# A change to a kernel

A Trainium2 kernel in raw Bass. Each change is traced through the code before it is run; then its result is given, and at the end why.

## The inputs

From the reference program:

~~~python
D_MODEL = 1024
BATCH = 1
SEQ = 512
DEPTH = 1
MEM_LEN = 256
CONV_W = 512
CONV_WIDTH = 3
ATT_HEADS = 8
ATT_DH = 64
ATT_W = ATT_HEADS * ATT_DH
MOBA_BLOCK = 256
MOBA_TOPK = 3
Q_CHUNK = 16
MEM_HEADS = 4
MEM_DH = 128
MEM_W = MEM_HEADS * MEM_DH
NUM_BUCKETS = 32
MAX_EXACT = NUM_BUCKETS // 2
MAX_DISTANCE = 1024
D_FF = 2816
FFN_CONV_WIDTH = 3
N_BRANCHES = 3
RMS_EPS = 1e-6
NEG = -1e30
IN_SPLITS = [CONV_W, CONV_W, CONV_W, ATT_W, ATT_W, ATT_W, MEM_W, D_MODEL, D_MODEL, D_MODEL]
IN_COLS = sum(IN_SPLITS)
IN_OFFSETS = list(np.cumsum(IN_SPLITS)[:-1])
HG_HEADS = 4
HG_DK = 128
HG_DV = 128
HG_WIDTH = HG_HEADS * HG_DV
SA_HEADS = 4
SA_DH = 64
SA_WIDTH = SA_HEADS * SA_DH
MEM_DH_2 = 64
MEM_WIDTH = MEM_HEADS * MEM_DH_2
MIX_WIDTH = HG_WIDTH + SA_WIDTH + MEM_WIDTH
IDX_HEADS = 8
IDX_DH = 64
TOPK_MAX = 256
N_MEM = 256
D_FF_2 = -(-8 * D_MODEL // (3 * 256)) * 256
CHUNK = 64
Q_BLOCK = 128
EPS = 1e-6
IN_WIDTH = sum(IN_SIZES)
f32 = jnp.float32
def setup_inputs(seed=0):
    out = dict(first_inputs(seed))
    for name, value in second_inputs(seed + 1).items():
        if name != "x":
            out[name + "_2"] = value
    return out
def setup_inputs(seed=0):
    import zlib
    import numpy as np
    out = dict(_drawn_inputs(seed))
    spreads = {}
    factors = {'g_mem': 7.573,
     'b_gate': 8.0,
     'ffn_conv_b': 5.857,
     'norm_mix_2': 6.531,
     'norm_mem_2': 41.967,
     'norm_ffn_2': 16.492,
     'hg_out_gain_2': 21.643,
     'sa_q_gain_2': 141.559,
     'sa_k_gain_2': 97.483,
     'mem_q_gain_2': 37.76,
     'mem_k_gain_2': 46.289}
    for name, (base, spread) in spreads.items():
        noise = np.random.default_rng([zlib.crc32(name.encode()), seed]).standard_normal(out[name].shape)
        drawn = base * np.exp(spread * noise) if base else spread * noise
        out[name] = __import__('jax').numpy.asarray(drawn.astype(out[name].dtype))
    for name, factor in factors.items():
        out[name] = (out[name] * factor).astype(out[name].dtype)
    return out
~~~

## The kernel

This version passes the check below. Parts that the changes do not touch are left out, as marked.

~~~python
import math
from contextlib import ExitStack
import numpy as np
import concourse.bass as bass
from concourse import mybir
F32 = mybir.dt.float32
F32R = mybir.dt.float32r
U8 = mybir.dt.uint8
ACT = mybir.ActivationFunctionType
ALU = mybir.AluOpType
AX = mybir.AxisListType
P = 128
D = 1024
KT = D // P
S = 512
TT = S // P
M = 256
MT = M // P
SLOT = 2048
COLS = SLOT // KT
DFF = 2816
FT = DFF // P
HEADS, DH = 8, 64
MHEADS, MDH = 4, 128
NB, NB_EXACT, NB_DIST = 32, 16, 1024
HG, HDK = 4, 128
# ... lines 27 to 32 left out
LEVELS = 7
VEC = {}
# ... lines 35 to 46 left out
FIRST = {}
_at = 0
for _name, _n in LOADS:
    FIRST[_name] = _at
    _at += _n
NLOADS = _at
UNITS = ([("mem", h, i, M) for h in range(MHEADS) for i in range(TT)]
         + [("att", h, i, P * (i + 1)) for h in range(HEADS) for i in range(TT)]
         + [("mem_2", h, i, M) for h in range(SAH) for i in range(TT)]
# ... lines 56 to 58 left out
S_BANKS, S_BANKS_2, T_BANK, O_BANK, TAIL_BANK = (4, 5, 0, 1), (4, 5, 0), 6, 7, 1
MIX_MEM, MIX_HG, MIX_SA = 0, 256, 768
TAIL = 18
NORM_HG = TAIL + 10
# ... lines 63 to 68 stand in the diff
        ("mem_2", KT), ("x_2", KT), ("turn_mix", KT), ("ffn_2", KT)]
LOW_END = {}
_at = 0
for _name, _n in LOWS:
# ... lines 73 to 76 left out
class Slot:
    def __init__(self, bank, before, ready, load, per=0, ready_per=0):
        self.bank, self.before, self.ready, self.load = bank, before, ready, load
        self.per, self.ready_per = per, ready_per
def plan_banks():
    used, told = [0] * 8, [0] * 8
    slot = {}
    def use(key, bank, load=None):
        if load is None:
            told[bank] += 1
        slot[key] = Slot(bank, used[bank], told[bank] if load is None else load + 1, load)
        used[bank] += 1
    def tiles(name, n, banks=(0, 1, 2, 3), first=None, per=1):
        for t in range(n):
            last = first is not None and t % per == per - 1
            use((name, t), banks[t % len(banks)], first + t // per if last else None)
# ... lines 93 to 142 left out
    tiles("mem_kv_2", 4, first=FIRST["mem_kv_2"], per=2)
    together("iq", FIRST["iq"])
    norm("x_2")
    tiles("ik", 1)
    use(("iwT", 0), 1, FIRST["idx"])
    use(("iw", 0), 2)
    tiles("turn_km", 2, (4, 5))
    for w in range(len(IDX)):
# ... lines 151 to 164 stand in the diff
    tiles("turn_kd", TT - 1, (TAIL_BANK,))
    tiles("state", TT - 1, (TAIL_BANK,))
    tiles("o_hg", TT, (TAIL_BANK,))
    tiles("turn_mix", KT)
    tiles("w_out_2", KT, first=FIRST["w_out_2"], per=2)
# ... lines 170 to 174 left out
class Chain:
    def __init__(self, engine, sem):
        self.engine, self.sem, self.n, self.add = engine, sem, 0, 0
    def __call__(self, ins):
        ins.then_inc(self.sem, 1)
        self.n += 1
        self.engine.wait_ge(self.sem, self.n + self.add)
    def enter(self, i, per):
        self.start, self.per, self.add = self.n, per, i * per
# ... lines 184 to 186 left out
        self.add = 0
def build(nc, A, out):
    slot = plan_banks()
    ctx = ExitStack()
    with ctx:
        base = (nc.sbuf_base + 63) // 64 * 64
        K = 1024
        def at(name, offset, shape, dt=F32):
            return nc.alloc_sbuf_tensor_at(name, [P, *shape], dt, offset=base + offset)
        x = at("x", 0, [KT, S])
        h_hi = at("h_hi", 16 * K, [KT, S], F32R)
        h_lo = at("h_lo", 32 * K, [KT, S], F32R)
# ... lines 199 to 208 left out
        ident = at("ident", small + 2816, [P])
# ... lines 210 to 212 left out
        AR = small + 4352
# ... lines 214 to 250 left out
        abs_z = at("abs_z", AR + 16 * K, [HG * S])
        km_tok = at("km_tok", AR + 24 * K, [MT, M])
        km_sq = at("km_sq", AR + 40 * K, [MT, M])
        kmT = [at("kmT_even", AR + 26 * K, [2, M]), at("kmT_odd", AR + 24 * K, [2, M])]
        vm = at("vm", AR + 28 * K, [MT, M])
        masks = at("masks", AR + 30 * K, [LEVELS + 1, P], U8)
        masks_in = at("masks_in", AR + 48 * K, [LEVELS + 1, P], mybir.dt.int32)
        causal = at("causal", AR + 31 * K, [P])
        iw = at("iw", AR + 31 * K + 512, [TT, IDXH])
        e_last = at("e_last", AR + 31 * K + 640, [HG, TT])
        iq = at("iq", AR + 32 * K, [4, S])
        v_hg = at("v_hg", AR + 32 * K, [TT, S])
# ... lines 263 to 269 stand in the diff
        sqT = at("sqT", AR + 56 * K, [2, S])
        skT = [at("skT_even", AR + 60 * K, [2, S]), at("skT_odd", AR + 16 * K, [2, S])]
        mqT = at("mqT", AR + 64 * K, [2, S])
        sv = at("sv", AR + 68 * K, [TT, M])
        lf = at("lf", AR + 72 * K, [HG * S])
# ... lines 275 to 282 stand in the diff
        mo_hi = at("mo_hi", AR + 16 * K, [KT, S], F32R)
        mo_lo = at("mo_lo", AR + 72 * K, [KT, S], F32R)
        aT = at("aT", 96 * K, [HG, TT * P])
        row_2 = [at(f"row_2{s}", AR + (72 + 2 * s) * K, [S]) for s in range(NLP)]
        pT_2 = [at(f"pT_2{s}", AR + (46 + 50 * s) * K, [TT, P]) for s in range(2)]
        assert base + AR + 98 * K <= nc.sbuf_usable_end, (base, AR, nc.sbuf_usable_end)
        bank = [ctx.enter_context(nc.psum_tensor(f"bank{b}", [P, 512], F32)) for b in range(8)]
        def sem(name):
            return ctx.enter_context(nc.semaphore(name))
# ... lines 292 to 300 left out
        set_up = sem("set_up")
# ... lines 302 to 321 left out
        relu_used = sem("relu_used")
        heads_sq = sem("heads_sq")
        heads_ms = sem("heads_ms")
        heads_norm = sem("heads_norm")
# ... lines 326 to 333 stand in the diff
        half_rms = sem("half_rms")
        gate_half, gate_done, hg_scaled = sem("gate_half"), sem("gate_done"), sem("hg_scaled")
        block = ctx.enter_context(nc.Block())
        def vcol(name, j):
            return vec[:, VEC[name] + j:VEC[name] + j + 1]
        def turn(key, i=None):
            return slot[key].before if i is None else slot[key].before + slot[key].per * i
        def completion(key, i=None):
# ... lines 342 to 344 left out
        def B(key):
            return bank[slot[key].bank]
        @block.sync
        def _(sp):
            def load(n):
                sp.dma_start(raw[n % 2][:, :], A["weights"][n, :, :]).then_inc(raw_full[n % 2], 16)
            def stream(first, last):
# ... lines 352 to 361 left out
                if (last - first) % 2:
                    sp.wait_ge(lo_ready, last - 2)
                    load(last - 1)
            def toeplitz(pair):
                if pair >= 2:
                    sp.wait_ge(neg_max, UNIT0["att"] + 2 * TT * (pair - 1))
                src = A["bias_scratch"]
# ... lines 369 to 377 left out
            sp.dma_start(ident[:, :], A["ident"]).then_inc(const_in, 16)
# ... lines 379 to 395 left out
            sp.dma_start(masks_in[:, :, :], A["masks"]).then_inc(mask_in, 16)
# ... lines 397 to 403 left out
        def _(pool):
            nc.gpsimd.memset(ones[:, :], 1.0).then_inc(set_up, 1)
            pool.wait_ge(set_up, 1)
            nc.gpsimd.memset(relb[NB:NB + 1, :], NEG).then_inc(set_up, 1)
            pool.wait_ge(set_up, 2)
# ... lines 409 to 413 left out
            nc.gpsimd.memset(k_odd[1][0:64, :, :], 0.0).then_inc(padded, 1)
            pool.wait_ge(padded, 3)
            pool.wait_ge(mask_in, 32)
            nc.gpsimd.tensor_copy(masks[:, :, :], masks_in[:, :, :]).then_inc(set_up, 1)
# ... lines 418 to 428 stand in the diff
            pool.wait_ge(padded, 5)
            pool.wait_ge(*completion(("turn_km", 1)))
            nc.gpsimd.memset(kmT[1][0:64, :, :], 0.0).then_inc(padded, 1)
            pool.wait_ge(padded, 6)
# ... lines 433 to 449 stand in the diff
            n = {"sq": 0, "heads": 0, "x": 0}
            def ready(key, i=None):
                act.wait_ge(*completion(key, i))
            def frees(key, ins):
                ins.then_inc(bank_free[slot[key].bank], 1)
            def round_w(m, i=None, per=0):
                if i is None:
                    if m >= NLOADS:
                        return
                    act.wait_ge(raw_full[m % 2], 16 * (m // 2 + 1))
                    if m >= 2:
                        act.wait_ge(w_used, m - 1)
                else:
                    act.wait_ge(raw_full[m % 2], 16 * (m // 2 + 1) + 8 * per * i)
                    act.wait_ge(w_used, m - 1 + per * i)
                nc.scalar.activation(w_hi[m % 2][:, :], raw[m % 2][:, :], ACT.Copy).then_inc(hi_ready, 1)
            def squares(src):
                if n["sq"] >= 2:
                    act.wait_ge(summed, n["sq"] - 1)
                nc.scalar.activation(square[n["sq"] % 2][:, 0:src.shape[-1]], src, ACT.Square).then_inc(squared, 1)
# ... lines 470 to 475 left out
            def raised(hi, src, gain, j):
                nc.scalar.activation(hi, src, ACT.Copy, scale=vcol(gain, j)).then_inc(rounded, 1)
# ... lines 478 to 481 left out
            def tokens_out(name, dst, first=0, count=TT):
                for t in range(first, first + count):
                    ready((name, t))
                    frees((name, t), nc.scalar.activation(dst(t), B((name, t))[:, 0:COLS], ACT.Copy,
                                                          scale=st[:, 5, t % TT:t % TT + 1]))
            def turned(name, tiles, dst, scale=1.0):
                for j in tiles:
                    ready((name, j))
                    nc.scalar.activation(dst(j), B((name, j))[:, :], ACT.Copy, scale=scale).then_inc(rounded, 1)
            def attention(kind, count, between=None):
                rb, tb = (row, pT) if kind in ("mem", "att") else (row_2, pT_2)
                for s in range(count + LAG):
                    if s < count:
# ... lines 495 to 497 left out
                        src = rb[w % NLP][:, 0:keys]
                        if UNITS[w][0] in ("mem", "mem_2"):
                            src = B(("S", w))[:, 0:keys]
                            if w >= NLP:
                                ready(("T", w - NLP))
                        nc.scalar.activation(rb[w % NLP][:, 0:keys], src, ACT.Exp, bias=mx[:, w % 8, 1:2],
                                             scale=MDH ** -0.5 if kind == "mem" else 1.0,
# ... lines 505 to 516 left out
            def head_squares(src, dst):
                nc.scalar.activation(dst, src, ACT.Square).then_inc(heads_sq, 1)
# ... lines 519 to 521 left out
            def wait_own(key):
                act.wait_ge(bank_free[slot[key].bank], turn(key) + 1)
# ... lines 524 to 544 left out
            for m in range(2):
                for t in (2 * m, 2 * m + 1):
                    ready(("mem_v", t))
                    frees(("mem_v", t), nc.scalar.activation(mv[:, t % 2, m * COLS:(m + 1) * COLS],
                                                             B(("mem_v", t))[:, 0:COLS], ACT.Copy,
                                                             scale=st[:, 5, 8 + t % 2:9 + t % 2]))
# ... lines 551 to 608 left out
            def up_turn(name, i=None):
                it = 0 if i is None else i + 1
                for m in range(2):
# ... lines 612 to 615 left out
                    for c in (2 * m, 2 * m + 1):
# ... lines 617 to 621 left out
                        nc.scalar.activation(y[c][:, :], tap[c % 2][:, :], ACT.Identity,
                                             bias=vec[:, bass.ds(j + VEC["ffn_conv_b"], 1)],
                                             scale=vec[:, bass.ds(j + (VEC["ffn_conv_w"] + 2 * 2 * FT), 1)]
# ... lines 625 to 658 left out
            for t in range(4):
                ready(("mem_kv_2", t))
                dst = km_tok if t < 2 else vm
                frees(("mem_kv_2", t), nc.scalar.activation(dst[:, t % 2, :], B(("mem_kv_2", t))[:, 0:M], ACT.Copy,
                                                            scale=st[:, 5, 10 + t % 2:11 + t % 2]))
# ... lines 664 to 675 left out
            for t in range(TT):
                ins = nc.scalar.activation(iw[:, t, :], B(("iw", 0))[:, t * IDXH:(t + 1) * IDXH], ACT.Copy,
                                           scale=st[:, 5, 4 + t:5 + t])
            frees(("iw", 0), ins)
            round_w(FIRST["hf"])
            for odd in range(2):
                rows_ = slice(64 * odd, 64 * odd + 64)
                for f in range(2):
                    ready(("turn_km", f))
                    ins = nc.scalar.activation(kmT[odd][rows_, f, :], B(("turn_km", f))[rows_, 0:M], ACT.Copy,
                                               scale=vcol("mem_k_gain", 0)[rows_, :])
# ... lines 687 to 694 left out
            def turned_heads(name, dst, gain):
                for f in range(2):
                    ready((name, f))
                    if name == "turn_sk":
                        nc.scalar.activation(dst[0][0:64, f, :], B((name, f))[0:64, :], ACT.Copy,
                                             scale=vcol(gain, 0)[0:64, :])
                        frees((name, f), nc.scalar.activation(dst[1][64:P, f, :], B((name, f))[64:P, :], ACT.Copy,
                                                              scale=vcol(gain, 0)[64:P, :]))
                        continue
                    frees((name, f), nc.scalar.activation(dst[:, f, :], B((name, f))[:, :], ACT.Copy,
                                                              scale=vcol(gain, 0)))
            round_w(FIRST["hf"] + 1)
            for m in range(2):
# ... lines 708 to 715 stand in the diff
            nc.scalar.activation(abs_z[:, :], abs_z[:, :], ACT.Ln, bias=1.0).then_inc(log_ready, 1)
            for m in range(2):
                round_w(FIRST["hq"] + m + 2)
                for t in (2 * m, 2 * m + 1):
                    wait_own(("hq", t))
# ... lines 721 to 757 stand in the diff
                    t = s // 2 - 9
                    if t == 0:
                        act.wait_ge(half_rms, 1)
                    ready(("hg", t))
                    half_ = st[:, 5, 12 + t % TT:13 + t % TT]
                    nc.scalar.activation(g_tok[t // TT][:, t % TT, :],
                                         B(("hg", t))[:, 0:COLS], ACT.Copy, scale=half_)
                    if t >= 2:
# ... lines 766 to 772 stand in the diff
                    ready(("turn_kd", c))
                    frees(("turn_kd", c), nc.scalar.activation(kT[:, c, :, :], B(("turn_kd", c))[:, :]
                                                               .rearrange("p (h d) -> p h d", d=HDK), ACT.Copy))
                if TAIL + 6 <= s < TAIL + 10:
                    c = s - TAIL - 6
                    ready(("o_hg", c))
                    if c >= 2:
                        act.wait_ge(summed, n["sq"] - 1)
                    nc.scalar.activation(hg_sq[c % 2][:, :], B(("o_hg", c))[:, :], ACT.Square).then_inc(squared, 1)
                    n["sq"] += 1
                    frees(("o_hg", c), nc.scalar.activation(mix[:, c, MIX_HG:MIX_SA], B(("o_hg", c))[:, :], ACT.Copy))
# ... lines 784 to 820 left out
        def _(dve):
            link = Chain(dve, dve_step)
            n = {"sum": 0, "root": 0, "low": 0, "heads": 0}
            def ready(key, i=None):
                dve.wait_ge(*completion(key, i))
            def frees(key, ins):
                ins.then_inc(bank_free[slot[key].bank], 1)
            def wait_free(key, i=None):
                dve.wait_ge(bank_free[slot[key].bank], turn(key, i) + 1)
            def split_w(m, i=None, per=0):
                if i is None and m >= NLOADS:
                    return
                dve.wait_ge(hi_ready, m + 1 if i is None else m + 1 + per * i)
                nc.vector.tensor_tensor(w_lo[m % 2][:, :], raw[m % 2][:, :], w_hi[m % 2][:, :].bitcast(F32),
                                        ALU.subtract).then_inc(lo_ready, 1)
# ... lines 836 to 843 left out
            def add_squares(first, tokens=S, into=None):
                into = ssq if into is None else into
                src = square[n["sum"] % 2][:, 0:tokens]
                dve.wait_ge(squared, n["sum"] + 1)
                if first:
                    nc.vector.tensor_copy(into[:, 0:tokens], src).then_inc(summed, 1)
                else:
                    dve.wait_ge(summed, n["sum"])
                    nc.vector.tensor_tensor(into[:, 0:tokens], into[:, 0:tokens], src, ALU.add).then_inc(summed, 1)
# ... lines 853 to 880 left out
            def low_part(lo, src, hi, key=None):
                n["low"] += 1
                dve.wait_ge(rounded, n["low"])
                nc.vector.tensor_tensor(lo, src, hi.bitcast(F32), ALU.subtract).then_inc(split, 1)
                if key is not None:
                    dve.wait_ge(split, n["low"])
                    dve.sem_inc(bank_free[slot[key].bank], 1)
            def low_gained(lo, src, gain, hi, j):
                n["low"] += 1
                dve.wait_ge(rounded, n["low"])
                nc.vector.scalar_tensor_tensor(out=lo, in0=src, scalar=vcol(gain, j), in1=hi.bitcast(F32),
                                               op0=ALU.mult, op1=ALU.subtract).then_inc(split, 1)
            def residual(name, src, gain, next_gain, tiles, between=None):
                spread = B(("spread", name))[:, :]
                ready(("spread", name))
                for j in tiles:
# ... lines 897 to 903 left out
                    nc.vector.tensor_tensor(x[:, j, :], x[:, j, :], src(j), ALU.add).then_inc(x_ready, 1)
# ... lines 905 to 944 left out
                            frees(("S", w), nc.vector.tensor_tensor_reduce(
                                out=rb[w % NLP][:, 0:keys], in0=S_, in1=bias_of(h, i), scale=1.0, scalar=-3e38,
                                op0=ALU.add, op1=ALU.max, accum_out=mx[:, w % 8, 0:1]))
# ... lines 948 to 1044 left out
            with dve.Fori(0, 3) as i:
                link.enter(i, 8)
                for half in range(2):
                    for m in range(3):
                        split_w(FIRST["branch"] + 3 * half + m + 1, i, 6)
                        for t in range(2 * m, 2 * m + 2) if m < 2 else ():
                            dve.wait_ge(merge_add, 1 + 4 * half + t + 8 * i)
                            ready(("branch", 8 * half + t), i)
                            normal("branch", 8 * half + t, gate[:, t, :])
                    for t in range(4):
                        c = 8 * half + 4 + t
                        dve.wait_ge(gated, 4 * half + t + 1 + 8 * i)
# ... lines 1057 to 1059 left out
                        dve.sem_inc(bank_free[4 + t], 1)
                        dve.wait_ge(merge_add, 4 + 4 * half + t + 8 * i)
                        nc.vector.tensor_tensor(merged[:, 4 * half + t, :], merged[:, 4 * half + t, :],
                                                part[t % 2][:, :], ALU.add).then_inc(merge_add, 1)
# ... lines 1064 to 1079 left out
            def up_turn(name, i=None):
                it = 0 if i is None else i + 1
                for m in range(2):
# ... lines 1083 to 1089 left out
                    for c in (2 * m, 2 * m + 1):
# ... lines 1091 to 1097 left out
                        nc.vector.scalar_tensor_tensor(
                            out=y[c][:, 2:], in0=tap[c % 2][:, 0:S - 2], scalar=vec[:, bass.ds(2 * it + col, 1)],
                            in1=y[c][:, 2:], op0=ALU.mult, op1=ALU.add).then_inc(conv_done, 1)
# ... lines 1101 to 1139 left out
            def head_norm(src, sq, tokens):
                width = tokens // P * SAH
                n["heads"] += 1
                dve.wait_ge(heads_sq, n["heads"])
                heads = lambda a: a[:, :, :].rearrange("p t (h d) -> p (t h) d", d=64)
                link(nc.vector.tensor_reduce(st[:, 0, 0:width], heads(sq), AX.X, ALU.add))
                link(nc.vector.tensor_scalar(st[:, 0, 0:width], st[:, 0, 0:width], 1.0 / 64, EPS, ALU.mult, ALU.add))
                dve.sem_inc(heads_ms, 1)
                inverse_root(width)
                nc.vector.tensor_tensor(heads(src), heads(src), st[:, 2, 0:width].unsqueeze(2)
                                        .to_broadcast([P, width, 64]), ALU.mult).then_inc(heads_norm, 1)
# ... lines 1151 to 1160 left out
            link(nc.vector.tensor_scalar(vec[:, VEC["sa_q_gain"]:VEC["sa_q_gain"] + 2],
                                         vec[:, VEC["sa_q_gain"]:VEC["sa_q_gain"] + 2], 64 ** -0.5, None, ALU.mult))
            split_w(FIRST["hf"])
            dve.wait_ge(set_up, 4)
            wait_free(("iw", 0))
            for w, (i, h) in enumerate(IDX):
# ... lines 1167 to 1170 left out
                nc.vector.scalar_tensor_tensor(out=sel[:, i, 0:keys], in0=relu[w % 2][:, 0:keys],
                                               scalar=iw[:, i, h:h + 1], in1=sel[:, i, 0:keys], op0=ALU.mult,
                                               op1=ALU.add).then_inc(relu_used, 1)
# ... lines 1174 to 1177 left out
            def top_keys(first, last):
                for r in range(first, last):
                    i, step = 1 + r // (TOPK // 8), r % (TOPK // 8)
                    scores = sel[:, i, 0:P * (i + 1)]
                    link(nc.vector.max(st[:, 4, 0:8], scores))
                    link(nc.vector.match_replace(scores, in_to_replace=st[:, 4, 0:8], in_values=scores,
                                                 imm_value=TAKEN))
                    if step == TOPK // 8 - 1:
                        link(nc.vector.tensor_scalar(scores, scores, TAKEN, NEG, ALU.not_equal, ALU.mult))
            for m in range(2):
                if m == 0:
                    split_w(FIRST["hf"] + 1)
                for t in (2 * m, 2 * m + 1):
                    ready(("hf", t))
                    normal("hf", t, lf[:, t * S:(t + 1) * S])
                split_w(FIRST["hf"] + m + 2)
                top_keys(5 * m, 5 * m + 5)
# ... lines 1195 to 1209 stand in the diff
            nc.vector.tensor_scalar(st[:, 5, 12:16], st[:, 5, 0:4], 0.5, None, ALU.mult).then_inc(half_rms, 1)
            def keep(h, lv, key):
                ready(key)
                frees(key, nc.vector.copy_predicated(
# ... lines 1214 to 1262 stand in the diff
                    ready(("state", c))
                    if c == 0:
                        link(nc.vector.tensor_copy(state[:, 0, :, :], B(("state", 0))[:, :]
                                                   .rearrange("p (h d) -> p h d", d=HDK)))
                    else:
                        for h in range(HG):
                            ins = nc.vector.scalar_tensor_tensor(
                                out=state[:, c, h, :], in0=state[:, c - 1, h, :], scalar=e_last[:, h, c:c + 1],
                                in1=B(("state", c))[:, h * HDK:(h + 1) * HDK], op0=ALU.mult, op1=ALU.add)
                        link(ins)
                    dve.sem_inc(bank_free[slot["state", c].bank], 1)
                    dve.sem_inc(state_ready, 1)
                if TAIL + 6 <= s < TAIL + 10:
                    c = s - TAIL - 6
                    dve.wait_ge(squared, n["sum"] + 1)
                    nc.vector.tensor_reduce(st[:, 0, HG * c:HG * (c + 1)], hg_sq[c % 2][:, :]
                                            .rearrange("p (h d) -> p h d", d=HDK), AX.X, ALU.add).then_inc(summed, 1)
                    n["sum"] += 1
                if s == NORM_HG - 1:
                    dve.wait_ge(summed, n["sum"])
                    link(nc.vector.tensor_scalar(st[:, 0, :], st[:, 0, :], 1.0 / HDK, EPS, ALU.mult, ALU.add))
                    dve.sem_inc(heads_ms, 1)
# ... lines 1285 to 1307 left out
            for j in range(KT):
                if 2 <= j < 6:
                    low_gained(mo_lo[:, j, :], B(("turn_mix", j))[:, :], "hg_out_gain", mo_hi[:, j, :], 0)
                    dve.wait_ge(split, n["low"])
                    dve.sem_inc(bank_free[slot["turn_mix", j].bank], 1)
# ... lines 1313 to 1363 left out
        def _(pe):
            n = {"diag": 0, "heads": 0}
            def claim(key, i=None):
                if slot[key].before or i is not None:
                    pe.wait_ge(bank_free[slot[key].bank], turn(key, i))
            def done(key, ins):
                ins.then_inc(completion(key)[0], 1)
            def weights(m, i=None, per=0):
                pe.wait_ge(lo_ready, m + 1 if i is None else m + 1 + per * i)
            def product(o, lh, ll, rh, rl, first, last):
                nc.tensor.matmul(o, lh, rh, start=first, stop=False)
                nc.tensor.matmul(o, lh, rl, start=False, stop=False)
                return nc.tensor.matmul(o, ll, rh, start=False, stop=last)
            def w(m, hi, ktiles=KT):
                return (w_hi if hi else w_lo)[m % 2][:, :].rearrange("p (k c) -> p k c", k=ktiles)
# ... lines 1379 to 1440 left out
            def attention(kind, count, qk, vv, between=None):
                rb, tb = (row, pT) if kind in ("mem", "att") else (row_2, pT_2)
                for s in range(count + LAG + 1):
                    if LAG <= s < count + LAG and UNITS[UNIT0[kind] + s - LAG][0] in ("mem", "mem_2"):
                        u_ = UNIT0[kind] + s - LAG
                        pe.wait_ge(exp_ready, u_ + 1)
                        pe.sem_inc(bank_free[slot["S", u_].bank], 1)
# ... lines 1448 to 1452 left out
                        done(("S", u_), nc.tensor.matmul(B(("S", u_))[:, 0:keys], q_, k_, start=True, stop=True))
# ... lines 1454 to 1490 left out
            pe.wait_ge(set_up, 2)
# ... lines 1492 to 1538 left out
            def conv_steps(s):
                for p_ in range(3 * s, 3 * s + 3) if s < HEADS * TT else ():
                    tile, kt = divmod(p_, KT)
                    ld, key = FIRST["cc"] + tile // 2, (("cc", "cv", "cb")[tile // 4], tile % 4)
# ... lines 1543 to 1555 left out
            with pe.Fori(0, 3) as i:
                for half in range(2):
                    for m in range(3):
                        ld = FIRST["branch"] + 3 * half + m
# ... lines 1560 to 1591 left out
            def down_(name, hidden):
                with pe.Fori(0, 2) as i:
                    for g in range(2):
                        for c in range(2):
                            claim((name, 2 * g + c), i)
                        for m in range(3):
                            ld = FIRST[name] + 3 * g + m
# ... lines 1599 to 1625 left out
            def turn_heads(name, src, tokens):
                n["heads"] += 1
                pe.wait_ge(heads_norm, n["heads"])
                turns(name, 2, lambda f, t: src[:, t, f * P:(f + 1) * P], tokens // P)
            ld = FIRST["idx"]
# ... lines 1631 to 1647 left out
            for w_, (i, h) in enumerate(IDX):
                claim(("idx", w_))
                done(("idx", w_), nc.tensor.matmul(B(("idx", w_))[:, 0:P * (i + 1)], iq[:, h // 2, i * P:(i + 1) * P],
# ... lines 1651 to 1653 left out
            def load_tokens(name, ld):
                weights(ld)
                for t in range(TT):
                    claim((name, t))
# ... lines 1658 to 1683 stand in the diff
                    claim(("turn_kd", c))
                    if c == 0:
                        pe.wait_ge(decayed, 1)
                    for h in range(HG):
                        ins = nc.tensor.transpose(B(("turn_kd", c))[:, h * P:(h + 1) * P], chunk(kk, h, c), ident[:, :])
                    done(("turn_kd", c), ins)
                elif 3 <= k < 6:
                    c = k - 3
                    claim(("state", c))
# ... lines 1693 to 1715 left out
            def value_gate_tail(s):
                for p_ in range(4 * s, 4 * s + 4) if s < 2 * SAH * TT else ():
                    t, kt = divmod(p_, KT)
                    ld, key, ts = FIRST["hi"] + t // TT, (("hi", "hg")[t // 8], t % 8), slice(t % TT * P, (t % TT + 1) * P)
# ... lines 1720 to 1730 left out
            wait_all("turn_mq", range(2))
# ... lines 1732 to 1763 left out
    for lv in range(LEVELS):
# ... lines 1765 to 1772 left out
def lay_out_weights(a):
# ... lines 1774 to 1787 left out
    hq, hf, hi, hg, sq, sk, sv, iq, ik, iw, mq = (w_in2[:, o[j]:o[j + 1]] for j in range(11))
# ... lines 1789 to 1794 left out
def columns(a):
# ... lines 1796 to 1798 left out
    heads = [np.tile(a[x + "_2"].reshape(-1), 2)[:, None] for x in ("sa_q_gain", "mem_q_gain", "sa_k_gain",
# ... lines 1800 to 1802 left out
def kernel(**inputs):
# ... lines 1804 to 1819 left out
    A = {name: nc.dram_tensor(name, value.shape, mybir.dt.from_np(value.dtype), kind="ExternalInput").ap()
         for name, value in arrays.items()}
    A["bias_scratch"] = nc.dram_tensor("bias_scratch", (HEADS, 1024), F32, kind="Internal").ap()
# ... lines 1823 to 1826 left out
~~~

## The check

Each version is built for the chip and then run in the instruction-level simulator with its race detector on. The run must end, and the outputs must be finite and agree with the reference within bounds. A version can fail by a data race, a semaphore race, a deadlock, NaN or inf, wrong values, a read of memory that it has not written, or a refusal by the build. The simulator fills memory that was never written with NaN and refuses most reads of bytes that still belong to an earlier tile. The race detector takes semaphore waits and drains, with what follows from them, as order. Queue order serves between TensorE's matmuls and transposes, except in the row-tile case below; on another engine it does not order a compute instruction's write after an earlier compute instruction's read, whatever the distance. It also counts as data races, when nothing orders them, two engines on one PSUM bank and 32-partition quadrant, reads included; two matmuls from different row tiles of one tiling mode into one bank and quadrant; and two Pool instructions in which different Q7 cores both read or both write the same 16 partitions, the cores being counted from each operand's start partition. A wait on an engine's compute instruction covers its earlier compute instructions. Most reads of SBUF or PSUM bytes last written under another tensor's name are refused, padding included.

## Change 1, to the kernel above

~~~diff
--- before.py
+++ after.py
@@ -63,6 +63,8 @@
 NLP = 4
 LAG = 3
 LEVEL_LOADS = ("sq", "sk", "mq", "sv")
+LEVEL_PRODUCTS = (32, 46, 60, 74, 88, 102, 115, 128)
+TURNS = {60: "turn_sq", 92: "turn_sk", 122: "turn_mq"}
 CONV_TILE = [(KT * t + KT - 1) // 3 + 1 for t in range(12)]
 CONV_STEPS = CONV_TILE[1:10:2]
 LOWS = [("mem", KT), ("x", KT), ("turn_mem", 4), ("turn_att", 4), ("conv", 4), ("merged", KT), ("ffn", KT),
@@ -151,14 +153,13 @@
         use(("idx", w), 4 + w % 4)
     tiles("hf", 4, first=FIRST["hf"], per=2)
     tiles("hq", 4, first=FIRST["hq"], per=2)
+    for t in range(16):
+        use((LEVEL_LOADS[t // 4], t % 4), t % 3, FIRST["sq"] + t // 4 if t % 4 == 3 else None)
+    for name in TURNS.values():
+        tiles(name, 2, (3,))
     tiles("self", HG, (4, 5, 6, 7))
     for lv in range(LEVELS):
-        if lv < len(LEVEL_LOADS):
-            tiles(LEVEL_LOADS[lv], 4, first=FIRST[LEVEL_LOADS[lv]], per=4)
-        if 1 <= lv <= 3:
-            tiles(("turn_sq", "turn_sk", "turn_mq")[lv - 1], 2, (4, 5))
-        for h in range(HG):
-            use(("level", lv, h), 4 + h)
+        tiles(("level", lv), 2, (4 + 2 * (lv % 2), 5 + 2 * (lv % 2)))
     attention("mem_2", 2 * SAH * TT)
     tiles("hi", 8, (2, 3), first=FIRST["hi"], per=4)
     tiles("hg", 8, (2, 3), first=FIRST["hg"], per=4)
@@ -263,7 +264,7 @@
         ik = [at(f"ik{s}", AR + (40 + 2 * s) * K, [S]) for s in range(2)]
         relu = [at(f"relu{s}", AR + (44 + 2 * s) * K, [S]) for s in range(2)]
         iwT = at("iwT", AR + 16 * K, [S])
-        tok = at("tok", AR + 40 * K, [TT, M])
+        tok = [at(f"tok{c}", AR + (40 - 20 * c) * K, [TT, M]) for c in range(2)]
         tok_sq = at("tok_sq", AR + 44 * K, [TT, M])
         state = at("state", AR + 80 * K, [TT - 1, HG, HDK])
         sel = at("sel", AR + 48 * K, [TT, S])
@@ -275,8 +276,7 @@
         kk = at("kk", AR + 80 * K, [HG * S])
         qf = at("qf", AR + 88 * K, [HG * S])
         sfx = at("sfx", AR, [HG * S])
-        ex = at("ex", AR + 8 * K, [HG * S])
-        z = at("z", AR + 32 * K, [HG * S])
+        z = [at(f"z{s}", AR + (32 - 24 * s) * K, [HG * S]) for s in range(2)]
         kT = at("kT", AR + 40 * K, [TT - 1, HG, HDK])
         hg_sq = [at(f"hg_sq{s}", AR + (20 + 2 * s) * K, [S]) for s in range(2)]
         th = [at(f"th{s}", AR + (24 + s) * K, [COLS]) for s in range(2)]
@@ -326,8 +326,8 @@
         log_in, log_ready, log_used = sem("log_in"), sem("log_ready"), sem("log_used")
         hq_ready = sem("hq_ready")
         rms_col = sem("rms_col")
-        e_ready, e_used, z_ready, prefix_ready = sem("e_ready"), sem("e_used"), sem("z_ready"), sem("prefix_ready")
-        suffix_ready = sem("suffix_ready")
+        up_ready, low_ready, z_ready, prefix_ready = sem("up_ready"), sem("low_ready"), sem("z_ready"), sem("prefix_ready")
+        suffix_ready, kk_ready = sem("suffix_ready"), sem("kk_ready")
         decayed, state_ready = sem("decayed"), sem("state_ready")
         stored = sem("stored")
         padded = sem("padded")
@@ -418,11 +418,9 @@
             pool.wait_ge(set_up, 3)
             nc.gpsimd.memset(sel[:, :, :], 0.0).then_inc(set_up, 1)
             pool.wait_ge(set_up, 4)
-            nc.gpsimd.memset(sfx[:, :], 0.0).then_inc(set_up, 1)
-            pool.wait_ge(set_up, 5)
             pool.wait_ge(bank_free[slot["spread", "x_2"].bank], turn(("spread", "x_2")) + 1)
             nc.gpsimd.memset(aT[:, :, :], 0.0).then_inc(set_up, 1)
-            pool.wait_ge(set_up, 6)
+            pool.wait_ge(set_up, 5)
             nc.gpsimd.memset(kmT[0][64:P, :, :], 0.0).then_inc(padded, 1)
             pool.wait_ge(padded, 4)
             nc.gpsimd.memset(skT[0][64:P, :, :], 0.0).then_inc(padded, 1)
@@ -433,17 +431,6 @@
             pool.wait_ge(log_used, 1)
             nc.gpsimd.memset(skT[1][0:64, :, :], 0.0).then_inc(padded, 1)
             pool.wait_ge(padded, 7)
-            for lv in range(LEVELS):
-                half = 1 << lv
-                pairs = lambda a: a[:, :].rearrange("p (n two l) -> p n two l", two=2, l=half)
-                blocks = HG * S // (2 * half)
-                pool.wait_ge(prefix_ready, lv + 1)
-                pool.wait_ge(e_ready, lv + 1)
-                if lv:
-                    pool.wait_ge(suffix_ready, lv)
-                nc.gpsimd.tensor_tensor(pairs(sfx)[:, :, 0, :], pairs(sfx)[:, :, 0, :],
-                                        pairs(lf)[:, :, 1, half - 1:half].to_broadcast([P, blocks, half]),
-                                        ALU.add).then_inc(suffix_ready, 1)
         @block.scalar
         def _(act):
             link = Chain(act, act_step)
@@ -708,8 +695,7 @@
                 round_w(FIRST["hf"] + m + 2)
                 for t in (2 * m, 2 * m + 1):
                     wait_own(("hf", t))
-                    nc.scalar.activation(abs_z[:, t * S:(t + 1) * S], lf[:, t * S:(t + 1) * S], ACT.Abs)
-                    nc.scalar.activation(kk[:, t * S:(t + 1) * S], lf[:, t * S:(t + 1) * S], ACT.Sigmoid, scale=-1.0
+                    nc.scalar.activation(abs_z[:, t * S:(t + 1) * S], lf[:, t * S:(t + 1) * S], ACT.Abs
                                          ).then_inc(log_in, 1)
             act.wait_ge(log_in, 4)
             link(nc.scalar.activation(abs_z[:, :], abs_z[:, :], ACT.Exp, scale=-1.0))
@@ -721,37 +707,46 @@
                     nc.scalar.activation(qf[:, t * S:(t + 1) * S], qf[:, t * S:(t + 1) * S], ACT.Silu
                                          ).then_inc(hq_ready, 1)
             act.wait_ge(relu_used, len(IDX))
+            act.wait_ge(log_used, 1)
+            nc.scalar.activation(kk[:, :], sfx[:, :], ACT.Exp, scale=-1.0).then_inc(kk_ready, 1)
             for lv in range(LEVELS):
                 half = 1 << lv
                 pairs = lambda a: a[:, :].rearrange("p (n two l) -> p n two l", two=2, l=half)
                 act.wait_ge(prefix_ready, lv + 1)
+                if lv >= 2:
+                    ready((("level", lv - 2), 1))
+                nc.scalar.activation(pairs(z[lv % 2])[:, :, 1, :], pairs(lf)[:, :, 1, :], ACT.Exp).then_inc(up_ready, 1)
                 if lv:
                     act.wait_ge(suffix_ready, lv)
-                    act.wait_ge(e_used, lv)
-                nc.scalar.activation(pairs(ex)[:, :, 0, :], pairs(sfx)[:, :, 0, :], ACT.Exp)
-                nc.scalar.activation(pairs(ex)[:, :, 1, :], pairs(lf)[:, :, 1, :], ACT.Exp).then_inc(e_ready, 1)
-                if 1 <= lv <= 4:
-                    round_w(FIRST["sq"] + lv + 1)
-                if 1 <= lv <= 3:
+                nc.scalar.activation(pairs(z[lv % 2])[:, :, 0, :], pairs(sfx)[:, :, 0, :], ACT.Exp, scale=-1.0
+                                     ).then_inc(low_ready, 1)
+                if lv in (2, 4, 6):
+                    name, dst, gain = (("turn_sq", sqT, "sa_q_gain"), ("turn_sk", skT, "sa_k_gain"),
+                                       ("turn_mq", mqT, "mem_q_gain"))[lv // 2 - 1]
+                    turned_heads(name, dst, gain)
+                for t in range((LEVEL_PRODUCTS[lv - 1] if lv else 0) // KT, LEVEL_PRODUCTS[lv] // KT):
+                    name, i = LEVEL_LOADS[t // 4], t % 4
+                    dst = (tok[0], tok[1], tok[0], sv)[t // 4]
+                    tokens_out(name, lambda t: dst[:, t, :], first=i, count=1)
+                    if i == 3 and name != "sv":
+                        wait_own((name, 3))
+                        head_squares(dst[:, :, :], tok_sq[:, :, :])
+                if lv in (0, 3, 5):
+                    round_w(FIRST["sq"] + {0: 2, 3: 3, 5: 4}[lv])
+                if lv in (1, 3, 5):
                     head_root(TT * SAH)
-                    turned_heads(*(("turn_sq", sqT, "sa_q_gain"), ("turn_sk", skT, "sa_k_gain"),
-                                   ("turn_mq", mqT, "mem_q_gain"))[lv - 1])
-                if lv < 3:
-                    tokens_out(LEVEL_LOADS[lv], lambda t: tok[:, t, :])
-                    wait_own((LEVEL_LOADS[lv], 3))
-                    head_squares(tok[:, :, :], tok_sq[:, :, :])
-                elif lv == 3:
-                    tokens_out("sv", lambda t: sv[:, t, :])
+            for t in range(LEVEL_PRODUCTS[LEVELS - 1] // KT, 16):
+                tokens_out("sv", lambda t: sv[:, t, :], first=t % 4, count=1)
             act.wait_ge(prefix_ready, LEVELS + 1)
-            act.wait_ge(e_used, LEVELS)
+            ready((("level", LEVELS - 2), 1))
+            nc.scalar.activation(z[1][:, :], lf[:, :], ACT.Exp).then_inc(up_ready, 1)
             act.wait_ge(suffix_ready, LEVELS)
-            nc.scalar.activation(ex[:, :], sfx[:, :], ACT.Exp).then_inc(e_ready, 1)
-            act.wait_ge(e_used, LEVELS + 1)
-            nc.scalar.activation(ex[:, :], lf[:, :], ACT.Exp).then_inc(e_ready, 1)
+            ready(("self", HG - 1))
+            nc.scalar.activation(kk[:, :], sfx[:, :], ACT.Exp, scale=-1.0).then_inc(decayed, 1)
             def value_gate_tail(s):
                 if s % 2 == 0 and 2 <= s <= 16:
                     if s == 2:
-                        ready(("level", LEVELS - 1, HG - 1))
+                        ready((("level", LEVELS - 1), 1))
                     tokens_out("hi", lambda t: v_hg[:, t % 4, t // 4 * COLS:(t // 4 + 1) * COLS], first=s // 2 - 1,
                                count=1)
                 if s % 2 == 0 and 18 <= s <= 32:
@@ -766,7 +761,7 @@
                         act.wait_ge(gate_done, t - 1)
                     ins = nc.scalar.activation(th[t % 2][:, :], B(("hg", t))[:, 0:COLS], ACT.Tanh, scale=half_)
                     frees(("hg", t), ins)
-                if s in (8, 16, 24):
+                if s in (0, 8, 16, 24):
                     round_w(FIRST["hi"] + s // 8 + 1)
                 if TAIL <= s < TAIL + 3:
                     c = s - TAIL
@@ -1195,15 +1190,17 @@
             for m in range(2):
                 if m == 0:
                     dve.wait_ge(log_in, 4)
-                    link(nc.vector.tensor_scalar(lf[:, :], lf[:, :], 0.0, None, ALU.min))
                     dve.wait_ge(log_ready, 1)
-                    nc.vector.tensor_tensor(lf[:, :], lf[:, :], abs_z[:, :], ALU.subtract).then_inc(log_used, 1)
+                    link(nc.vector.scalar_tensor_tensor(out=sfx[:, :], in0=lf[:, :], scalar=0.0, in1=abs_z[:, :],
+                                                        op0=ALU.max, op1=ALU.add))
+                    nc.vector.scalar_tensor_tensor(out=lf[:, :], in0=lf[:, :], scalar=0.0, in1=abs_z[:, :],
+                                                   op0=ALU.min, op1=ALU.subtract).then_inc(log_used, 1)
                 for t in (2 * m, 2 * m + 1):
                     ready(("hq", t))
                     normal("hq", t, qf[:, t * S:(t + 1) * S])
                 split_w(FIRST["hq"] + m + 2)
                 top_keys(10 + 5 * m, 15 + 5 * m)
-            dve.wait_ge(set_up, 6)
+            dve.wait_ge(set_up, 5)
             dve.wait_ge(log_used, 1)
             dve.sem_inc(prefix_ready, 1)
             dve.wait_ge(hq_ready, 4)
@@ -1214,49 +1211,55 @@
                     aT[:, h, :].rearrange("p (c t) -> p c t", t=P),
                     masks[:, lv, :].unsqueeze(1).to_broadcast([P, TT, P]),
                     B(key)[:, :].rearrange("p (c t) -> p c t", t=P)))
-            for lv in range(LEVELS + 1):
-                for h in range(HG):
-                    if lv == 0:
-                        keep(h, LEVELS, ("self", h))
-                    else:
-                        if lv == 1:
-                            wait_free(("self", h))
-                        else:
-                            wait_free(("level", lv - 2, h))
-                        keep(h, lv - 1, ("level", lv - 1, h))
-                if lv == LEVELS:
-                    break
+            def keep_level(lv):
+                l_ = 1 << lv
+                for c in range(2):
+                    key = (("level", lv), c)
+                    if lv:
+                        wait_free((("level", lv - 1), c))
+                    ready(key)
+                    frees(key, nc.vector.copy_predicated(
+                        aT[:, 2 * c:2 * c + 2, :].rearrange("p h t -> p (h t)")
+                        .rearrange("p (c n two l) -> p c n two l", c=2 * TT, two=2, l=l_)[:, :, :, 1, :],
+                        masks[:, lv, :].rearrange("p (n two l) -> p n two l", two=2, l=l_)[:, :, 1, :].unsqueeze(1)
+                        .to_broadcast([P, 2 * TT, P // (2 * l_), l_]),
+                        B(key)[:, :].rearrange("p (c n l) -> p c n l", c=2 * TT, l=l_)))
+            for lv in range(LEVELS):
                 half = 1 << lv
                 pairs = lambda a: a[:, :].rearrange("p (n two l) -> p n two l", two=2, l=half)
                 blocks = HG * S // (2 * half)
-                dve.wait_ge(e_ready, lv + 1)
-                nc.vector.tensor_tensor(pairs(z)[:, :, 0, :], pairs(kk)[:, :, 0, :], pairs(ex)[:, :, 0, :], ALU.mult)
-                link(nc.vector.tensor_tensor(pairs(z)[:, :, 1, :], pairs(qf)[:, :, 1, :], pairs(ex)[:, :, 1, :],
-                                             ALU.mult))
-                dve.sem_inc(z_ready, 1)
-                dve.sem_inc(e_used, 1)
+                dve.wait_ge(up_ready, lv + 1)
+                z_up = pairs(z[lv % 2])[:, :, 1, :]
+                nc.vector.tensor_tensor(z_up, z_up, pairs(qf)[:, :, 1, :], ALU.mult).then_inc(z_ready, 1)
+                dve.wait_ge(low_ready, lv + 1)
+                nc.vector.tensor_tensor(pairs(sfx)[:, :, 0, :], pairs(sfx)[:, :, 0, :],
+                                        pairs(lf)[:, :, 1, half - 1:half].to_broadcast([P, blocks, half]),
+                                        ALU.subtract).then_inc(suffix_ready, 1)
                 dve.wait_ge(suffix_ready, lv + 1)
                 nc.vector.tensor_tensor(pairs(lf)[:, :, 1, :], pairs(lf)[:, :, 1, :],
                                         pairs(lf)[:, :, 0, half - 1:half].to_broadcast([P, blocks, half]),
                                         ALU.add).then_inc(prefix_ready, 1)
-                dve.wait_ge(prefix_ready, lv + 2)
-                if 1 <= lv <= 3:
-                    head_norm(tok, tok_sq, S)
-                if 1 <= lv <= 4:
-                    split_w(FIRST["sq"] + lv + 1)
-                top_keys((20, 24, 26, 29, 32, 34, 34)[lv], (24, 26, 29, 32, 34, 34, 34)[lv])
-            dve.wait_ge(e_ready, LEVELS + 1)
-            link(nc.vector.tensor_tensor(kk[:, :], kk[:, :], ex[:, :], ALU.mult))
-            dve.sem_inc(decayed, 1)
-            dve.sem_inc(e_used, 1)
-            dve.wait_ge(e_ready, LEVELS + 2)
-            nc.vector.tensor_copy(e_last[:, :, :], ex[:, :].rearrange("p (h c t) -> p h c t", h=HG, t=P)[:, :, :, P - 1])
-            link(nc.vector.tensor_tensor(qf[:, :], qf[:, :], ex[:, :], ALU.mult))
+                if lv == 0:
+                    for h in range(HG):
+                        keep(h, LEVELS, ("self", h))
+                    for h in range(HG):
+                        wait_free(("self", h))
+                else:
+                    keep_level(lv - 1)
+                if lv in (1, 3, 5):
+                    head_norm(tok[lv // 2 % 2], tok_sq, S)
+                if lv in (1, 4, 6):
+                    split_w(FIRST["sq"] + {1: 2, 4: 3, 6: 4}[lv])
+                top_keys(20 + 2 * lv, 22 + 2 * lv)
+            keep_level(LEVELS - 1)
+            dve.wait_ge(up_ready, LEVELS + 1)
+            nc.vector.tensor_copy(e_last[:, :, :], z[1][:, :].rearrange("p (h c t) -> p h c t", h=HG, t=P)[:, :, :, P - 1])
+            link(nc.vector.tensor_tensor(qf[:, :], qf[:, :], z[1][:, :], ALU.mult))
             def value_gate_tail(s):
                 if 1 <= s <= 14:
                     top_keys(33 + s, 34 + s)
                 for part_ in range(2):
-                    if s - part_ in (8, 16, 24):
+                    if s - part_ in (0, 8, 16, 24):
                         split_part(FIRST["hi"] + (s - part_) // 8 + 1, part_)
                 if TAIL + 3 <= s < TAIL + 6:
                     c = s - TAIL - 3
@@ -1658,26 +1661,56 @@
                     done((name, t), token_tile(B((name, t))[:, 0:COLS], ld, t, h_hi, h_lo))
             def chunk(a, h, c):
                 return a[:, h * S + c * P:h * S + (c + 1) * P]
+            def level_products(first, last):
+                for p_ in range(first, last):
+                    t, kt = divmod(p_, KT)
+                    ld, key, ts = FIRST["sq"] + t // 4, (LEVEL_LOADS[t // 4], t % 4), slice(t % TT * P, (t % TT + 1) * P)
+                    if p_ in TURNS or p_ - 3 in TURNS:
+                        f = int(p_ not in TURNS)
+                        name = TURNS[p_ - 3 * f]
+                        if f == 0:
+                            n["heads"] += 1
+                            pe.wait_ge(heads_norm, n["heads"])
+                        src = tok[int(name == "turn_sk")]
+                        claim((name, f))
+                        for i in range(TT):
+                            ins = nc.tensor.transpose(B((name, f))[:, i * P:(i + 1) * P], src[:, i, f * P:(f + 1) * P],
+                                                      ident[:, :])
+                        done((name, f), ins)
+                    if kt == 0:
+                        if t % 4 == 0:
+                            weights(ld)
+                        claim(key)
+                    ins = product(B(key)[:, 0:COLS], h_hi[:, kt, ts], h_lo[:, kt, ts], w(ld, 1)[:, kt, :],
+                                  w(ld, 0)[:, kt, :], kt == 0, kt == KT - 1)
+                    if kt == KT - 1:
+                        done(key, ins)
+            level_products(0, LEVEL_PRODUCTS[0])
+            pe.wait_ge(hq_ready, 4)
+            pe.wait_ge(kk_ready, 1)
+            for h in range(HG):
+                claim(("self", h))
+                for c in range(TT):
+                    ins = nc.tensor.matmul(B(("self", h))[:, c * P:(c + 1) * P], chunk(kk, h, c),
+                                           chunk(qf, h, c), start=True, stop=True)
+                done(("self", h), ins)
             for lv in range(LEVELS):
-                if lv < len(LEVEL_LOADS):
-                    load_tokens(LEVEL_LOADS[lv], FIRST[LEVEL_LOADS[lv]])
-                if lv == 0:
-                    pe.wait_ge(hq_ready, 4)
-                    for h in range(HG):
-                        claim(("self", h))
-                        for c in range(TT):
-                            ins = nc.tensor.matmul(B(("self", h))[:, c * P:(c + 1) * P], chunk(kk, h, c),
-                                                   chunk(qf, h, c), start=True, stop=True)
-                        done(("self", h), ins)
-                if 1 <= lv <= 3:
-                    turn_heads(("turn_sq", "turn_sk", "turn_mq")[lv - 1], tok, S)
+                half = 1 << lv
                 pe.wait_ge(z_ready, lv + 1)
+                pe.wait_ge(low_ready, lv + 1)
                 for h in range(HG):
-                    claim(("level", lv, h))
+                    key = (("level", lv), h // 2)
+                    if h % 2 == 0:
+                        claim(key)
                     for c in range(TT):
-                        ins = nc.tensor.matmul(B(("level", lv, h))[:, c * P:(c + 1) * P], chunk(z, h, c),
-                                               chunk(z, h, c), start=True, stop=True)
-                    done(("level", lv, h), ins)
+                        z_ = chunk(z[lv % 2], h, c)
+                        upper = z_.rearrange("p (n two l) -> p n two l", two=2, l=half)[:, :, 1, :]
+                        at_ = (h % 2 * TT + c) * P // 2
+                        ins = nc.tensor.matmul(B(key)[:, at_:at_ + P // 2].rearrange("p (n l) -> p n l", l=half), z_,
+                                               upper, start=True, stop=True)
+                    if h % 2:
+                        done(key, ins)
+                level_products(LEVEL_PRODUCTS[lv], LEVEL_PRODUCTS[lv + 1])
             def tail(k):
                 if 0 <= k < 3:
                     c = k
~~~

### Trace

1. Hunks in diff order.
- Constants: `LEVEL_PRODUCTS` and `TURNS` are added.
- `plan_banks`: 16 level-load tiles go on banks `t % 3`, the turns on bank 3, `self` on 4 to 7, and the levels on 4/5 or 6/7 as two tiles.
- Buffers: `tok` becomes a pair at AR+40K and AR+20K; `ex` goes; `z` becomes a pair at AR+32K and AR+8K.
- Semaphores: `e_ready` and `e_used` go; `up_ready`, `low_ready` and `kk_ready` arrive.
- Pool: the `sfx` memset and the suffix additions go; the `aT` memset is now `set_up` 5.
- Scalar: `kk` is `Exp(-sfx)`; the level loop is rewritten; `round_w` also runs at `s == 0`.
- Vector: `sfx` starts as a softplus; `keep_level`, the suffix subtraction and the head norms at levels 1, 3, 5 are new.
- Tensor: `level_products` interleaves products and turns; level matmuls stream only upper halves.

2. Values. `sfx = max(f,0) + abs_z` with `abs_z` = ln(1+exp(-|f|)) is softplus(f), so exp(-sfx) is sigmoid(-f), the old `kk`. Subtracting the upper half's last `lf` from `sfx` multiplies exp(-sfx) by the old factor. The subtraction comes before `lf` is updated, as the `suffix_ready` wait between them makes sure. The algebra holds.

3. Initial writes. Is `sfx` safe without the memset? The Vector engine writes all 2048 columns, and Scalar reads them only after `act.wait_ge(log_used, 1)`. The first of the two instructions is held by `link` and the second increments `log_used`. That closes it.

4. Does the removed `dve.wait_ge(prefix_ready, lv + 2)` leave a Vector read after write on `lf`? At level lv the Vector engine waits for `up_ready` lv+1. Scalar raises it only after `prefix_ready` lv+1, which includes the update of level lv-1. Ordered.

5. Reuse of `z[lv % 2]`. At lv >= 2 Scalar waits for `ready((("level", lv - 2), 1))`. The PE had waited for both `z_ready` and `low_ready` of that level, so earlier reads and writes on all three engines come before. `z[1]` at the end waits for level 5, the last odd level; `v_hg` over `z[0]` waits for level 6.

6. Other memory. `tok[1]` takes AR+20K to 24K, inside old `abs_z` (16K to 24K), last read before `log_used`; `skT_odd` ends at 20K. `tok[0]` is rewritten by mq at level 3, after Scalar had `ready` on turn_sq at level 2. `z[1]` takes 8K to 16K, the former `ex`. The final `kk` write waits for `ready(("self", HG - 1))`. These are ordered.

7. Operand shapes. At half = 1 the moving operand is [P, 64, 1] and the output [P, 64, 1]. Each chunk yields 64 columns, eight of them 512 columns, one bank. In `keep_level` the views are [P, 8, n, l] for the destination, the mask and the bank. These agree. Scalar and Vector may read PSUM, and banks 4/5 and 6/7 alternate.

8. Product schedule. PE runs p 0..31 first, then after level lv p from `LEVEL_PRODUCTS[lv]` to `[lv+1]`: 32-45, 46-59, 60-73, 74-87, 88-101, 102-114, 115-127. Scalar at level lv drains tiles `[lv-1]//8` up to `[lv]//8`: level 0: 0-3; 1: 4; 2: 5, 6; 3: 7, 8; 4: 9, 10; 5: 11; 6: 12, 13; after the loop: 14, 15.

9. Claims at first trips. Tile 3 (p=24) takes bank 0, which tile 0 frees in Scalar's level 0. Up to the freeing of tile 0, Scalar's level 0 waits only for `prefix_ready` 1 and tile 0, not for anything that PE does later. Tile 3 then goes on, and `self` and level 0 follow. Later, tile 5 needs 2 (level 0), tile 7 needs 4 (level 1), and tile 9 needs 6 (level 2). Each is freed before PE needs it.

10. Weights. `round_w(sq+2)` at level 0 needs tile 3 complete; sq+3 at level 3 needs tile 7; sq+4 at level 5 needs tile 11. All are finished in PE runs that precede or need nothing of the waiting point. The splits at Vector levels 1, 4, 6 come before PE needs loads mq at p=64 and sv at p=96, and hi after the loop. No cycle here.

11. Turns at level 2. Scalar calls `turned_heads("turn_sq", ...)` before it drains tiles 5 and 6. PE reaches p=60 and p=63 inside tile 7, claimed at p=56 against tile 4, which is already free. Bank 3 is separate. It passes.

12. Turns at level 4. turn_sk stands at p=92 and 95, inside tile 11, claimed at p=88 against tile 8, freed at level 3. Tile 12 at p=96 is claimed only after the turn. It passes.

13. Turns at level 6. turn_mq stands at p=122 and 125. Does PE pass a claim first that Scalar has not yet freed? p=120 has `t, kt = 15, 0`, so `claim(key)` runs for ("sv", 3). Its bank is 15 % 3 = 0, and the previous user of bank 0 is tile 12, ("sv", 0), 12 % 3 = 0. `claim` waits for `bank_free[0]` to reach `before`, which counts tile 12.

14. Who frees tile 12? Only `tokens_out` on Scalar. Level 5 drains `range(88 // 8, 102 // 8)` = tile 11. Level 6 drains `range(102 // 8, 115 // 8)` = 12, 13, but that loop stands after `if lv in (2, 4, 6): ... turned_heads(name, dst, gain)`.

15. `turned_heads` begins with `ready(("turn_mq", 0))`, which needs PE's `done` at p=122. PE stands at p=120 until Scalar frees tile 12. Scalar stands before the instruction that frees it. Each engine issues its own stream in program order, so neither can skip. The wait is circular on every schedule.

16. Could another increment of bank 0 break it? The plan puts only tiles 0, 3, 6, 9, 12 and 15 there in this stretch, and the mem_2 S units come later on PE. Vector's level 6 frees only banks 4 to 7. No.

17. Remaining places. `round_w` at s=0 and `split_part` at s=0/1 lie past the cycle. The body of `attention`, where `between` is called, is left out, and does not bear on this.

18. Weighing. The accesses before level 6 are ordered and the values are sound. The certain fault is the cycle between PE's claim of ("sv", 3) on bank 0 and Scalar's wait for turn_mq at level 6. The run should stop there before any output is complete; the forecast is a deadlock.

Verdict before the run: it deadlocks (chance of passing: 3 in 100).

### Result

The version deadlocked.

~~~text
DeadlockException: Deadlock detected!
simulate(): machine quiescent with 25 timeline(s) still parked — deadlock:
  core 0 I-10303: parked on SemWait { wait: SyncWait { sync_type: semaphore, id: 96, ant_name: Some("barrier_Pool_Activation_PE_DVE_SP_gather"), wait_mode: sem_ge_imm, wait_value: Some(4), wait_reg: None }, receive_overhead_ns: 8 }
  core 0 I-10318: parked on SemWait { wait: SyncWait { sync_type: semaphore, id: 103, ant_name: Some("lo_ready"), wait_mode: sem_ge_reg, wait_value: None, wait_reg: Some("SP_tmp_321") }, receive_overhead_ns: 0 }
  core 0 I-1540: parked on SemWait { wait: SyncWait { sync_type: semaphore, id: 108, ant_name: Some("bank_ready3"), wait_mode: sem_ge_imm, wait_value: Some(9), wait_reg: None }, receive_overhead_ns: 8 }
  core 0 I-3939: parked on SemWait { wait: SyncWait { sync_type: semaphore, id: 160, ant_name: Some("up_ready"), wait_mode: sem_ge_imm, wait_value: Some(8), wait_reg: None }, receive_overhead_ns: 7 }
[cut]
~~~

## Trying a fix

Steps 13 to 15 found it. The wait for `bank_ready3` at 9 fits Scalar's `ready(("turn_mq", 0))`; `up_ready` at 8 is Vector's wait after the levels. The excerpt is cut before any PE claim. Draining tiles 12 and 13 before the turn opens the cycle.

~~~diff
--- before.py
+++ after.py
@@ -721,8 +721,4 @@
                 nc.scalar.activation(pairs(z[lv % 2])[:, :, 0, :], pairs(sfx)[:, :, 0, :], ACT.Exp, scale=-1.0
                                      ).then_inc(low_ready, 1)
-                if lv in (2, 4, 6):
-                    name, dst, gain = (("turn_sq", sqT, "sa_q_gain"), ("turn_sk", skT, "sa_k_gain"),
-                                       ("turn_mq", mqT, "mem_q_gain"))[lv // 2 - 1]
-                    turned_heads(name, dst, gain)
                 for t in range((LEVEL_PRODUCTS[lv - 1] if lv else 0) // KT, LEVEL_PRODUCTS[lv] // KT):
                     name, i = LEVEL_LOADS[t // 4], t % 4
@@ -732,4 +728,8 @@
                         wait_own((name, 3))
                         head_squares(dst[:, :, :], tok_sq[:, :, :])
+                if lv in (2, 4, 6):
+                    name, dst, gain = (("turn_sq", sqT, "sa_q_gain"), ("turn_sk", skT, "sa_k_gain"),
+                                       ("turn_mq", mqT, "mem_q_gain"))[lv // 2 - 1]
+                    turned_heads(name, dst, gain)
                 if lv in (0, 3, 5):
                     round_w(FIRST["sq"] + {0: 2, 3: 3, 5: 4}[lv])
~~~

Tiles 12 and 13 end at p=103 and p=111, before PE's level 6, so Scalar can free bank 0 and PE can reach p=122. At levels 2 and 4 the drained tiles also end before the turn, and tile 8 still enters `tok[0]` only after turn_sq. Semaphore counts per bank stay the same. The remaining risk is a fault in the tail, which the deadlock kept from completing, partly in left-out lines. Chance of passing: 84 in 100.

The patched version passed the check.

The pass confirms that the cycle is gone and that no second fault hid behind it in the simulator; the patched version was not run on a chip. The count of 9 on `bank_ready3` cannot be recounted here, because part of `plan_banks` is left out. Vector's wait for `up_ready` at 8 places Scalar independently: Scalar had raised `low_ready` for level 6 but had not reached the exponential after the loop. The patch cures the fault without a new semaphore wait. It gives up a little of Scalar's order: the turns at levels 2 and 4 now also stand behind the drains, where the old order was sound. Moving turn_mq in `TURNS` is another place to mend, not tried. Both of its transposes, at its key and three products later, must come ahead of the claim at p = 120, so the key may be at most 117.

## Why change 1 failed

The deciding rule comes from the code: waits and the increments that meet them sit in the fixed order of two instruction streams, so an increment placed behind a wait cannot help the other stream to satisfy that wait. Before the change, the four tiles of a level load took banks 0 to 3 and the turns banks 4 and 5. The claims ahead of a turn thus needed only drains of the level before. A chip would hang as well, since nothing that can still run increments `bank_free[0]`; not run there.

The trace in hindsight. Steps 13 to 15 decided it. Recounting the product ranges, drained tiles, banks and buffer offsets gives the same numbers. Steps 11 and 12 rightly cleared the same call order at levels 2 and 4: those turns lie inside tiles 7 and 11, whose banks had been freed a level earlier. The pass of the patched version settles, for the simulator, the doubts about `z`, `tok` and operand shapes closed in steps 3 to 7, and the left-out `attention` body of step 17.

To carry over. When one engine's products and transposes are interleaved by an index, list for each transpose the bank claims that precede it in that stream, and check that the draining engine frees those banks before it waits for the transpose. Do this for every trip, since here only the last of three turns had in front of it a claim on a bank that Scalar frees only after its wait for that turn; the claim at p = 88, before turn_sk, was on a bank freed at level 3.
